# Two-layer block: attention with state-space mixing, short convolution, gated feed-forward layers

A Trainium2 kernel in Tile, and a series of changes to it. Each change is traced through the code, then its result is given.

The kernel keeps the residual `xt` in SBUF and runs a hybrid attention and state-space layer, a feed-forward, a short convolution and a second feed-forward that uses seven products per tile. Weights arrive by DMA in the order of `self.plan`; `split` turns each into a high and a low part, and `mm3` adds three matmuls per product into PSUM. `take`, `get` and `release` walk the plan with at most three large pieces held. After the first ones, modulation vectors are made by the generator `ada_rest`, which `pump` advances one step at a time between matmuls, while `tick` starts the normalisation jobs in `self.due` after a set number of matmul columns. From the first `project` on, TensorE follows program order, and the dependencies recorded per tile order the other engines.

## The inputs

The reference program's inputs, by name, type and shape:

~~~text
x: float32 [1, 512, 1024]
c: float32 [1, 1024]
ctx: float32 [1, 256, 1024]
c_ctx: float32 [1024]
ada_w: float32 [2, 1024, 6144]
ada_b: float32 [2, 6144]
norm_mix: float32 [2, 1024]
norm_ffn: float32 [2, 1024]
ffn_w_gate: float32 [2, 1024, 2816]
ffn_w_up: float32 [2, 1024, 2816]
ffn_w_down: float32 [2, 2816, 1024]
hy_w_in: float32 [1, 1024, 2064]
hy_q_norm: float32 [1, 64]
hy_k_norm: float32 [1, 64]
hy_conv_w: float32 [1, 3, 768]
hy_conv_b: float32 [1, 768]
hy_dt_bias: float32 [1, 2, 8]
hy_a_log: float32 [1, 2, 8]
hy_d_skip: float32 [1, 8]
hy_ssm_norm: float32 [1, 512]
hy_w_out: float32 [1, 1024, 1024]
sc_w_in: float32 [1, 1024, 3072]
sc_conv_w: float32 [1, 3, 1024]
sc_w_out: float32 [1, 1024, 1024]
final_norm: float32 [1024]
~~~

## The kernel

This version passes the check below. Parts that the changes do not touch are left out, as marked.

~~~python
from contextlib import ExitStack
import numpy as np
import concourse.bass as bass
from concourse import mybir
F32 = mybir.dt.float32
F32R = mybir.dt.float32r
I32 = mybir.dt.int32
AF = mybir.ActivationFunctionType
ALU = mybir.AluOpType
AX = mybir.AxisListType
PSUM = bass.MemoryType.PSUM
P = 128
D = 1024
KC = D // P
T = 512
TC = 256
NF = 22
EPS = 1e-6
NEG = -1e30
RS_C1, RS_C2 = 0.703952253, 2.38924456
RS_K = (8.0 / 3 / RS_C1) ** 2
CHUNKS = 6
VEC = {}
# ... lines 24 to 28 left out
NVEC = _at
ROW = {"dt_bias": (0, 16), "a_log": (16, 16), "q_norm": (32, 64), "k_norm": (96, 64)}
NROW = 160
CON = {"ident": (0, 0), "ones": (0, 128), "fold": (0, 256), "pick": (0, 384), "tri_le": (1, 0), "tri_ge": (1, 128),
       "cos": (2, 0), "sin": (2, 128)}
CAT = (0, 388, 644, 900)
NCON = CAT[-1]
SEVEN = (1,)
GROUPS = ((0, 5), (5, 10), (10, 14), (14, 18), (18, 22))
QUARTERS = 5
def steps():
    out = [("A", 0), ("A", 1), ("A", 2), None]
    for f in range(NF):
        out += [("A", f)] * (f > 2) + [("B", f), ("C", f)]
        out += [("D", g) for g in range(len(GROUPS) - 1) if GROUPS[g][1] == f]
    return out
class Pair:
    def __init__(self, pool, name, nk, n=T):
        self.n = n
        self.tiles = [pool.tile([P, n // TC, nk, TC], F32R, name=f"{name}_{x}") for x in ("hi", "lo")]
    def at(self, k, e=None):
        return [a[:, :, k, :] if e is None else a[:, e, k, :] for a in self.tiles]
    def tok(self, k, c):
        return [a[:, c // 2, k, (c % 2) * P:(c % 2) * P + P] for a in self.tiles]
class Hidden:
    def __init__(self, pool):
        self.pool, self.tiles = pool, {}
    def new(self, f):
        n = max(b - a for a, b in GROUPS) + 1
        self.tiles[f] = [self.pool.tile([P, 2, TC], F32R, name=f"ffn_h_{x}", tag=f"ffn_h_{x}", bufs=n)
                         for x in ("hi", "lo")]
        return self.tiles[f]
    def at(self, f, e=None):
        return [a if e is None else a[:, e] for a in self.tiles[f]]
class Shifted:
    def __init__(self, of, by):
        self.of, self.by = of, by
    def at(self, k, e=None):
        return self.of.at(k + self.by, e)
def halves(ap):
    return ap.rearrange("p (a b) -> p a b", a=2)
class Block:
    def __init__(self, ctx, tc, t):
        self.ctx, self.tc, self.nc, self.t = ctx, tc, tc.nc, t
        self.queue = []
        self.due = []
        self.plan, self.used = [], 0
        for q in range(4):
            self.plan.append((t["w_kvd"][:, 2 * q:2 * q + 2, :], 544))
        for q in range(4):
            self.plan.append((t["w_q"][:, 2 * q:2 * q + 2, :], 1024))
        for j in range(10):
            self.plan.append((t["w_f"][j], 1024))
        self.plan += [(t["w_o"][d], 1024) for d in range(KC)]
        self.made, self.freed, self.pieces = 0, 0, []
        for i in range(2):
            if i == 1:
                self.plan += [(t["w_sc"][j, x], 1024) for j in range(KC) for x in (1, 2, 0)]
                self.plan += [(t["w_so"][d], 1024) for d in range(KC)]
            if i in SEVEN:
                raw = {}
                for x in steps():
                    if x is not None:
                        self.plan += self.prepare(raw, i, *x)
            else:
                for f in range(NF):
                    self.plan += [(t["w_gu"][i, f, x], 1024) for x in range(2)]
                    self.plan += [self.down(i, d, g) for g in range(len(GROUPS) - 1) if f == GROUPS[g][1]
                                  for d in range(KC)]
            self.plan += [self.down(i, d, len(GROUPS) - 1) for d in range(KC)]
    def down(self, i, d, g):
        lo, hi = GROUPS[g]
        return self.t["w_dn"][i, d, :, lo:hi, :], P * (hi - lo)
    def prepare(self, raw, i, kind, f):
        nc, t = self.nc, self.t
        if kind == "D":
            return [self.down(i, d, f) for d in range(KC)]
        def first():
            st = raw[f] = self.wp.tile([P, 1024], F32, name="wst", tag="wst", bufs=3)
            nc.sync.dma_start(out=st, in_=t["w_gu"][i, f, 0])
            return self.rounded(self.wp, "whi", "wlo", 3, st)
        def sums():
            a1, a2 = raw[f], self.sv.tile([P, 1024], F32, name="wsu", tag="wsu", bufs=2)
            nc.sync.dma_start(out=a2, in_=t["w_gu"][i, f, 1])
            h = slice(0, 512), slice(512, 1024)
            st = self.sv.tile([P, 1024], F32, name="wsa", tag="wsa", bufs=1)
            s3, s4 = (self.sv.tile([P, 512], F32, name=x, tag=x, bufs=n) for x, n in (("ws3", 1), ("ws4", 2)))
            nc.gpsimd.tensor_tensor(st[:, h[1]], a2[:, h[0]], a2[:, h[1]], ALU.add)
            nc.gpsimd.tensor_tensor(st[:, h[0]], st[:, h[1]], a1[:, h[0]], ALU.subtract)
            nc.gpsimd.tensor_tensor(s3, a1[:, h[0]], a2[:, h[0]], ALU.subtract)
            nc.gpsimd.tensor_tensor(s4, a1[:, h[1]], st[:, h[0]], ALU.subtract)
            raw[f] = s3, s4, a2[:, h[1]]
            return self.rounded(self.wp, "whi", "wlo", 3, st)
        def small(x):
            return lambda: self.rounded(self.sv, "qhi", "qlo", QUARTERS, raw[f][x])
        return {"A": [first], "B": [sums, small(0)], "C": [small(1), small(2)]}[kind]
    def rounded(self, pool, hi, lo, bufs, src):
        n = src.shape[-1]
        w = [pool.tile([P, n], F32R, name=x, tag=x, bufs=bufs) for x in (hi, lo)]
        self.split(*w, src)
        return w, n
    def pool(self, name, bufs=1, **kw):
        return self.ctx.enter_context(self.tc.tile_pool(name=name, bufs=bufs, **kw))
    def pump(self, n, queue=None):
        queue = self.queue if queue is None else queue
        while n > 0 and queue:
            try:
                next(queue[0])
                n -= 1
            except StopIteration:
                queue.pop(0)
    def split(self, hi, lo, src):
        nc = self.nc
        nc.scalar.copy(hi, src)
        nc.vector.tensor_tensor(lo, src, hi.bitcast(F32), ALU.subtract)
    def feed(self):
        while self.made < len(self.plan):
            x = self.plan[self.made]
            large = sum(1 for w, n in self.pieces[self.freed:] if n > 512)
            if large >= 3 or len(self.pieces) - self.freed - large >= QUARTERS:
                return
            self.pieces.append(x() if callable(x) else self.weight(*x))
            self.made += 1
    def take(self, ahead=2):
        n = self.used
        self.used += 1
        self.release(n + ahead - 2)
        return self.pieces[n][0]
    def get(self):
        self.feed()
        self.used += 1
        return self.pieces[self.used - 1][0]
    def release(self, n):
        for x in range(self.freed, n):
            self.pieces[x] = None, self.pieces[x][1]
        self.freed = max(self.freed, n)
        self.feed()
    def weight(self, src, n):
        nc = self.nc
        st = self.wp.tile([P, 1024], F32, name="wst", tag="wst", bufs=3)
        nc.sync.dma_start(out=st[:, :n], in_=src)
        hi, lo = (self.wp.tile([P, 1024], F32R, name=x, tag=x, bufs=3) for x in ("whi", "wlo"))
        self.split(hi[:, :n], lo[:, :n], st[:, :n])
        return (hi, lo), 1024
    def mm3(self, out, a, b, start, stop):
        nc = self.nc
        nc.tensor.matmul(out, lhsT=a[0], rhs=b[0], start=start, stop=False)
        nc.tensor.matmul(out, lhsT=a[0], rhs=b[1], start=False, stop=False)
        nc.tensor.matmul(out, lhsT=a[1], rhs=b[0], start=False, stop=stop)
        if self.due:
            self.tick(3 * int(np.prod(out.shape[1:])))
    def tick(self, cols):
        while self.due:
            job, left = self.due[0]
            if left > cols:
                self.due[0] = (job, left - cols)
                return
            cols -= left
            wait = next(job, None)
            if wait is None:
                self.due.pop(0)
            else:
                self.due[0] = (job, wait)
    def flush(self, n=0):
        while len(self.due) > n:
            self.tick(1 << 30)
    def rsqrt(self, pool, ss, n, mean, eps):
        nc = self.nc
        v, y, t, q = (pool.tile([P, n], F32, name=f"rs_{x}", tag=f"rs_{x}{n}", bufs=2) for x in "vytq")
# ... lines 198 to 207 left out
    def vec(self, name, i=0, n=None):
        at, m = VEC[name]
        return self.vecs[:, at + i:at + i + (m - i if n is None else n)]
    def row(self, name):
        at, m = ROW[name]
        return self.rows[:, at:at + m]
    def con(self, name, n=128):
        x, at = CON[name]
        return self.cons[x][:, at:at + n]
    def setup(self):
# ... lines 218 to 223 left out
        self.vecs = cp.tile([P, NVEC], F32, name="vecs")
        self.cons = [cp.tile([P, CAT[1]], F32, name="cons0")]
# ... lines 226 to 228 left out
        self.sc = cp.tile([P, 2, KC], F32, name="silu_c")
        cc = self.vecs[:, 0:16].rearrange("p (a b) -> p a b", a=2)
        th = cp.tile([P, 2, KC], F32, name="silu_t")
# ... lines 232 to 234 left out
        self.mod = cp.tile([P, 2, 6, KC], F32, name="mod")
        self.cmod = cp.tile([P, 2, KC], F32, name="cmod")
        self.gsc = cp.tile([P, 2, 2, KC], F32, name="gsc")
        self.cgsc = cp.tile([P, KC], F32, name="cgsc")
        self.red = cp.tile([P, 12, 16], F32, name="ada_red")
    def psA(self, shape=(P, 512)):
        return self.ps.tile(list(shape), F32, name="psA", tag="A", bufs=3)
    def psV(self, shape=(P, 512)):
        return self.ps.tile(list(shape), F32, name="psV", tag="V", bufs=1)
    def psS(self):
        return self.ps.tile([P, 1024], F32, name="psS", tag="S", bufs=2)
    def strips(self, ps, w, lhsT, first, last):
        for i in range(2):
            for h in range(2):
                g = 32 * (2 * i + h)
                self.nc.tensor.matmul(ps[g:g + 32, 0:256], lhsT=lhsT[i], rhs=w[:, i, 256 * h:256 * h + 256],
                                      start=first, stop=last)
    def ada_first(self, pool, jobs):
        nc, t = self.nc, self.t
        scw = pool.tile([P, KC, 2, 16], F32, name="silu_w")
# ... lines 255 to 257 left out
        for n, j in enumerate((0, 2, 1, 3)):
            part, half = j // 2, j % 2
            ps = self.psS()[:, 0:512]
            for q in range(4):
                w = pool.tile([P, 2, 512], F32, name="adaw", tag="adaw", bufs=12)
# ... lines 263 to 266 left out
            r = pool.tile([P, 256], F32, name="strip_r", tag="strip_r", bufs=2)
# ... lines 268 to 280 left out
    def ada_rest(self, pool, layer, parts, acc=None, bufs=2, tag=None):
        nc, t = self.nc, self.t
        np_ = len(parts)
        step = 2 if tag is None else 1
        for n, part in enumerate(parts):
            for j in range(2):
                if acc is None:
                    a, tr = (pool.tile([P, 512], F32, name=x, tag=x, bufs=1) for x in ("ada_acc", "ada_tr"))
                else:
                    a, tr = acc
                for k in range(0, KC, step):
                    if pool is not None:
                        w = pool.tile([P, step, 512], F32, name="ada_st", tag=tag or "ada_st", bufs=bufs)
                    else:
                        w = halves(self.wp.tile([P, 1024], F32, name="wst", tag="wst", bufs=3))
                    nc.sync.dma_start(out=w, in_=t["ada"][layer, part * 2 + j, :, k:k + step, :])
                    for i in range(step):
                        c = self.sc[:, 0, k + i:k + i + 1]
                        if k + i == 0:
                            nc.vector.tensor_scalar(a, w[:, i], c, None, ALU.mult)
                        else:
                            nc.vector.scalar_tensor_tensor(a, w[:, i], c, a, ALU.mult, ALU.add)
                    if k < KC - step:
                        yield
                nc.vector.transpose(tr, a)
                nc.vector.tensor_reduce(self.red[:, 2 * n + j], tr.rearrange("p (b i) -> p b i", i=32), AX.X, ALU.add)
                yield
        ps = self.psA((P, 2 * np_, 4, 4))
        nc.tensor.matmul(ps, lhsT=self.con("fold"), rhs=self.red[:, 0:2 * np_], start=True, stop=True)
        m = self.mod[:, layer, parts[0]:parts[0] + np_, :]
        b = self.vec("ada_b", layer * 48 + parts[0] * 8, 8 * np_)
        for q in range(4):
            r = slice(32 * q, 32 * q + 32)
            nc.vector.tensor_tensor(m[r].rearrange("p a (b c) -> p (a b) c", b=2), ps[r, :, :, q],
                                    b[r].rearrange("p (a c) -> p a c", c=4), ALU.add)
        for part in parts:
            if part in (1, 4):
                g = self.vec("norm_mix" if part == 1 else "norm_ffn", layer * 8, 8)
                nc.vector.scalar_tensor_tensor(self.gsc[:, layer, part // 4], self.mod[:, layer, part], 1.0, g,
                                               ALU.add, ALU.mult)
        yield
    def stats(self, pool, xt, n, groups=1, eng=None):
# ... lines 323 to 327 left out
        for g in range(groups):
            acc = None
            for k in range(g * per, g * per + per):
                sq = pool.tile([P, n], F32, name="sq", tag=f"sq{n}", bufs=3)
# ... lines 332 to 344 left out
    def bcast(self, r, nt, groups=1):
        out = []
        for g in range(groups):
            rb = self.psA((P, nt * P))
            for i in range(nt):
                self.nc.tensor.matmul(rb[:, i * P:(i + 1) * P],
                                      lhsT=r[:, g * nt + i:g * nt + i + 1].broadcast_to([P, P]),
                                      rhs=self.ident, start=True, stop=True)
            out.append(rb)
        return out
    def square(self, xt, d, e):
# ... lines 356 to 358 left out
        if d == 0:
            self.acc = pool.tile([P, T], F32, name="sq_acc", tag="sq_acc", bufs=1)
            nc.scalar.activation(self.acc, xt[:, 0], AF.Square)
            return
        sq = pool.tile([P, n], F32, name="sq", tag=f"sq{n}", bufs=2)
# ... lines 364 to 367 left out
    def renorm(self, terms, use):
        nc = self.nc
        yield 3500
        ss = self.psV((P, 2))
        for i in range(2):
            for x in terms:
                nc.tensor.matmul(ss[:, i:i + 1], lhsT=x[:, i * P:(i + 1) * P], rhs=self.con("ones", 1),
                                 start=(x is terms[0]), stop=(x is terms[1]))
        r = self.rsqrt(self.np, ss, 2, 1.0 / D, EPS)
        yield 8500
        use(self.bcast(r, 2)[0])
    def hybrid(self):
        nc, tc, t = self.nc, self.tc, self.t
        h = self.act
        hcp = tc.tile_pool(name="ctx_h", bufs=1, side="right")
        hp = hcp.__enter__()
        hc = Pair(hp, "hc", KC, TC)
        with tc.tile_pool(name="start", bufs=1) as sp:
            ct = sp.tile([P, KC, TC], F32, name="ctxT")
            xt = sp.tile([P, KC, T], F32, name="xT0")
            def load(a, src):
                for k in range(0, KC, 4):
                    nc.sync.dma_start(out=a[:, k:k + 4], in_=t[src][:, k:k + 4])
            def spread(ss, n):
                r = self.rsqrt(sp, ss, n // P, 1.0 / D, EPS)
                rb = sp.tile([P, n], F32, name="rb", tag=f"rb{n}")
                nc.scalar.copy(rb, self.bcast(r, n // P)[0])
                return rb
            both = ((ct, TC, nc.gpsimd), (xt, T, nc.vector))
            def begin():
                rows = [self.stats(sp, a, n, eng=eng) for a, n, eng in both]
                for (a, n, eng), ss in zip(both, rows):
                    rb = spread(ss, n)
                    for k in range(KC):
                        eng.tensor_tensor(a[:, k], a[:, k], rb, ALU.mult)
            def weights():
                self.feed()
            load(ct, "ctxT")
            load(xt, "xT")
            for half in self.ada_first(sp, {(0, 0): begin, (2, 0): weights}):
                for k in range(4 * half, 4 * half + 4):
                    for a, n, eng in both:
                        x = a is xt
                        g, s = (self.gsc[:, 0, 0], self.mod[:, 0, 0]) if x else (self.cgsc, self.cmod[:, 0])
                        u = sp.tile([P, n], F32, name="mod_u", tag=f"mod_u{n}", bufs=3)
# ... lines 413 to 417 left out
        with tc.tile_pool(name="mix", bufs=1) as mp:
            return self.mixer(mp, h, hc, hcp)
    def mixer(self, mp, h, hc, hcp):
        nc, tc, t = self.nc, self.tc, self.t
        kt = [mp.tile([P, 768], F32R, name=f"kt{g}") for g in range(2)]
        vz = mp.tile([P, CHUNKS, 2, 192], F32, name="vz")
        nc.gpsimd.memset(vz, 1.0)
        dt = mp.tile([P, CHUNKS, 16], F32, name="dt")
        qd = mp.tile([P, 4, 8, 2, 64], F32, name="qd")
        self.xd = {}
        scm = tc.tile_pool(name="ssm", bufs=1)
        sm = scm.__enter__()
        ppm = tc.tile_pool(name="proj", bufs=1, side="right")
        pp = ppm.__enter__()
        self.rows = pp.tile([P, NROW], F32, name="rows")
        nc.sync.dma_start(out=self.rows, in_=t["rows"])
        for x, pool in ((1, mp), (2, pp)):
            self.cons.append(pool.tile([P, CAT[x + 1] - CAT[x]], F32, name=f"cons{x}"))
# ... lines 436 to 446 left out
        ssk = pp.tile([P, CHUNKS, 2], F32, name="ssk")
        ssq = pp.tile([P, 4, 8], F32, name="ssq")
        kn = pp.tile([P, CHUNKS, 2, 64], F32, name="kn")
        qn = qd[:, :, :, 0, :]
        for c in range(CHUNKS):
            k3 = kv[c][:, 0:128].rearrange("p (a b) -> p a b", a=2)
            sq = pp.tile([P, 2, 64], F32, name="ksq", tag="ksq", bufs=2)
# ... lines 454 to 467 left out
        for c in range(4):
            q3 = qp[c].rearrange("p (a b) -> p a b", a=8)
            sq = pp.tile([P, T], F32, name="cs_a", tag="cs_a512", bufs=2).rearrange("p (a b) -> p a b", a=8)
# ... lines 471 to 474 left out
        xf = sm.tile([P, 4, T], F32, name="xf")
        zf = sm.tile([P, 4, T], F32, name="zf")
        bf = sm.tile([P, T], F32, name="bf")
        cf = sm.tile([P, T], F32, name="cf")
        xtok = sm.tile([P, CHUNKS, T], F32, name="xtok")
        btok = sm.tile([P, CHUNKS, 2, 2, 64], F32, name="btok")
        sd = {"xtok": xtok, "btok": btok, "hin": [sm.tile([P, 512], F32, name=f"hin{c}") for c in range(4)]}
        self.ssd_decay(mp, dt, sd)
        cw = sm.tile([P, 24], F32, name="half_conv")
        at = VEC["conv_w"][0]
        nc.vector.tensor_scalar(cw, self.vecs[:, at:at + 24], 0.5, None, ALU.mult)
        def feature(j, pool, tag):
# ... lines 487 to 495 left out
            if j < 6:
# ... lines 497 to 499 left out
                if pc is not None:
                    dc = pool.tile([P, TC], F32, name="ctx_f", tag="ctx_f", bufs=1)
                    self.conv_silu(pool, dc, pc, cw, j, TC)
                    self.to_tok(j, dc, 0, 2, xtok, btok)
            else:
                th = pool.tile([P, 4, P], F32, name="cs_t", tag=tag, bufs=2).rearrange("p a b -> p (a b)")
# ... lines 506 to 516 left out
        scm2 = tc.tile_pool(name="ssm2", bufs=1, reuse_waits="tile")
        sm = scm2.__enter__()
        apm = tc.tile_pool(name="attn", bufs=1, side="right", reuse_waits="tile")
# ... lines 520 to 536 left out
    def heads_prep(self, mp, pp, ssk, ssq, kn, qn, kt, qd):
# ... lines 538 to 543 left out
        for nm in ("k_norm", "q_norm"):
            g = self.row(nm)
            tt = pp.tile([P, 4, 4, 32], F32, name=nm + "_tab")
# ... lines 547 to 550 left out
        for c in range(CHUNKS):
            kd = pp.tile([P, 2, 2, 64], F32, name="kd", tag="kd", bufs=1)
# ... lines 553 to 576 left out
    def rope(self, pool, dst, src, tab, nh):
# ... lines 578 to 581 left out
        for i, j in ((0, 1), (2, 3)):
            u = pool.tile([P, nh, 32], F32, name="rp_u", tag=f"rp_u{nh}", bufs=2)
            v = pool.tile([P, nh, 32], F32, name="rp_v", tag=f"rp_v{nh}", bufs=2)
# ... lines 585 to 590 left out
    def conv_silu(self, pool, dst, ps, cw, j, n):
        nc = self.nc
        acc = pool.tile([P, n], F32, name="cs_a", tag=f"cs_a{n}", bufs=n // 256)
        th = pool.tile([P, n], F32, name="cs_t", tag=f"cs_t{n}", bufs=n // 256)
        nc.scalar.activation(acc, ps, AF.Identity, bias=cw[:, 18 + j:19 + j], scale=cw[:, 6 + j:7 + j])
        nc.vector.scalar_tensor_tensor(acc[:, 1:n], ps[:, 0:n - 1], cw[:, j:j + 1], acc[:, 1:n], ALU.mult, ALU.add)
        nc.vector.scalar_tensor_tensor(acc[:, 0:n - 1], ps[:, 1:n], cw[:, 12 + j:13 + j], acc[:, 0:n - 1],
                                       ALU.mult, ALU.add)
        nc.scalar.activation(th, acc, AF.Tanh)
        nc.vector.scalar_tensor_tensor(dst, th, 1.0, acc, ALU.add, ALU.mult)
# ... lines 601 to 613 left out
    def ssd_decay(self, mp, dt, sd):
        nc, tc = self.nc, self.tc
        f96 = lambda n: mp.tile([P, CHUNKS, 16], F32, name=n)
        aneg = mp.tile([P, 16], F32, name="aneg")
# ... lines 618 to 645 left out
        dhi = mp.tile([P, CHUNKS, 16], F32R, name="dta_hi")
        dlo = mp.tile([P, CHUNKS, 16], F32R, name="dta_lo")
        self.split(dhi, dlo, dta)
        sd.update(wd=wd, dec=dec, dta=(dhi, dlo))
    def ssd_masks(self, mp, sd):
        nc = self.nc
        tri = mp.tile([P, 6, P], F32R, name="tri")
        band = mp.tile([P, 192], F32R, name="band")
# ... lines 654 to 664 left out
    def ssd_states(self, sp, sd, c, dirs, tag):
        nc = self.nc
        out = []
        for g in range(2):
            xw = sp.tile([P, 512], F32, name="xw", tag=tag, bufs=2).rearrange("p (a b c) -> p a b c", a=2, b=4)
# ... lines 670 to 711 left out
    def ssd(self, mp, sm, m, dt, xf, zf, bf, cf, sd, feature):
        nc, tc = self.nc, self.tc
        hin, xtok = sd["hin"], sd["xtok"]
        cdup = [sm.tile([P, T], F32, name=f"cdup{g}") for g in range(2)]
# ... lines 716 to 718 left out
        spm = tc.tile_pool(name="chunk", bufs=1, reuse_waits="tile")
        sp = spm.__enter__()
        def advance(a, b):
            for f, t, e in ((a, a + 1, 0), (b, b - 1, 1)):
                self.ssd_advance(sd, hin[t], hin[f], self.ssd_states(sp, sd, 2 + f, (e,), "da"), 2 + f, e)
# ... lines 724 to 742 left out
        with tc.tile_pool(name="gate", bufs=1) as sp:
# ... lines 744 to 749 left out
            for j in range(4):
                u = sp.tile([P, T], F32, name="yu", tag="yu", bufs=2)
# ... lines 752 to 754 left out
    def ssd_unit(self, sp, c, g, dt, sd, bf, cf, cdup, xf, y):
# ... lines 756 to 763 left out
        for e, nm in enumerate(("tri_le", "tri_ge")):
# ... lines 765 to 767 left out
            for i, d in enumerate(sd["dta"]):
                w = sp.tile([P, 4, P], F32R, name="da", tag="da", bufs=2)
# ... lines 770 to 776 left out
        cbs = sp.tile([P, P], F32, name="cbs", tag="cbs", bufs=2)
        nc.scalar.copy(cbs, cb)
        ce = sp.tile([P, 4, P], F32, name="ce", tag="ce", bufs=2)
        nc.scalar.activation(ce, ep, AF.Exp)
        lx = sp.tile([P, 2, 4, P], F32, name="lx", tag="lx", bufs=2)
# ... lines 782 to 800 left out
    def attn_prep(self, ap, qd, k1, n, ones):
# ... lines 802 to 805 left out
        q1, q2 = (ap.tile([P, T], F32R, name=x, tag=x, bufs=2) for x in ("q1", "q2"))
# ... lines 807 to 810 left out
        mx = ap.tile([P, 4], F32, name="mx", tag="mx", bufs=2)
        dm = ap.tile([P, 4, P], F32R, name="dm", tag="dm", bufs=1)
# ... lines 813 to 823 left out
    def attn_head(self, ap, q, kt, vz, u, hh):
# ... lines 825 to 828 left out
        def scores(c):
            s = self.psS()
            for a in range(2):
                ks = slice((c + a) * P, (c + a + 1) * P)
                for x in range(2):
                    nc.tensor.matmul(s[:, a * T:a * T + T], lhsT=kt[x][:, ks], rhs=q[x], start=(x == 0), stop=(x == 1))
            es[c] = ap.tile([P, 2, T], F32, name="ex", tag="ex", bufs=2)
            nc.scalar.activation(es[c].rearrange("p a b -> p (a b)"), s, AF.Exp, scale=0.125)
        def values(c):
            e = es.pop(c)
            for a in range(2):
                kc = c + a + 2 if c < 4 else c + a - 4
                nc.tensor.matmul(av, lhsT=vz[:, kc, vs], rhs=e[:, a], start=(c + a == 0), stop=(c + a == CHUNKS - 1))
# ... lines 842 to 854 left out
    def attention(self, ap, m, qd, kt, vz, ones):
        nc = self.nc
        kt = [(k, ap.tile([P, 768], F32R, name=f"kn{g}")) for g, k in enumerate(kt)]
# ... lines 858 to 872 left out
        for n in range(8):
            if n % 2 == 0:
                u = [ap.tile([P, T], F32, name=x, tag=x, bufs=1) for x in ("ao", "as")]
# ... lines 876 to 887 left out
            if n % 2:
                rt = ap.tile([P, 16, 32], F32, name="rt", tag="rt", bufs=1)
                flat = rt.rearrange("p a b -> p (a b)")
                nc.vector.transpose(flat, u[1])
                rs = ap.tile([P, 16], F32, name="rs", tag="rs", bufs=1)
# ... lines 893 to 895 left out
                nc.vector.tensor_tensor(u[0], u[0], u[1], ALU.mult)
                self.split(*m.at(n // 2), halves(u[0]))
            q = qn
            if n < 6:
# ... lines 900 to 903 left out
            yield
    def project(self, xt, m, gate, between, nk=KC, order=None, tail=1, lead=0, more=True):
        nc = self.nc
        order = list(range(nk)) if order is None else order
        def load(ahead=2):
            out = {}
            for k0 in range(0, nk, KC):
                w = self.take(ahead - k0 // KC)
                for k in range(k0, min(k0 + KC, nk)):
                    out[k] = [a[:, (k - k0) * P:(k - k0 + 1) * P] for a in w]
            return out
        def accumulate(d, w, e=None, ps=None, ks=order):
            ts = slice(0, T) if e is None else slice(TC * e, TC * e + TC)
            ps = self.psA()[:, ts] if ps is None else ps
            for k in ks:
                self.mm3(ps, w[k], m.at(k, e), k == order[0], k == order[-1])
            if ks[-1] != order[-1]:
                return ps
            nc.vector.scalar_tensor_tensor(xt[:, d, ts], ps, gate[:, d:d + 1], xt[:, d, ts], ALU.mult, ALU.add)
            terms = self.square(xt, d, e)
            if not more:
                nc.scalar.activation(xt[:, d, ts], xt[:, d, ts], AF.Copy, scale=self.vec("final", d, 1))
            return terms
        if lead:
            ws = [load(2 - d) for d in range(lead)]
            part = [accumulate(d, ws[d], ks=order[:-1]) for d in range(lead)]
            for d in range(lead):
                accumulate(d, ws[d], ps=part[d], ks=order[-1:])
        for d in range(lead, KC - tail):
            accumulate(d, load())
            self.pump(3)
        ws = [load(2 - i) for i in range(tail)]
        for e in range(2):
            for i, d in enumerate(range(KC - tail, KC)):
                terms = accumulate(d, ws[i], e)
            job = self.renorm(terms, lambda rb, e=e: between(e, rb))
            self.due.append((job, next(job)))
    def entry(self, xt, i, j):
        nc = self.nc
        gsc, sh = self.gsc[:, i, j, :], self.mod[:, i, 3 * j, :]
        seven = j == 1 and i in SEVEN
        def affine(u, k, eng):
            if eng is nc.scalar:
                nc.scalar.activation(u, u, AF.Identity, bias=sh[:, k:k + 1], scale=gsc[:, k:k + 1])
            else:
                eng.tensor_scalar(u, u, gsc[:, k:k + 1], sh[:, k:k + 1], ALU.mult, ALU.add)
        def split(dst, u, eng):
            nc.scalar.copy(dst[0], u)
            eng.tensor_tensor(dst[1], u, dst[0].bitcast(F32), ALU.subtract)
        def run(e, rb):
            ts = slice(TC * e, TC * e + TC)
            if seven and e:
                return combine(rb)
            for k in range(KC):
                u = self.np.tile([P, TC], F32, name="nm_u", tag="nm_u", bufs=3) if not seven else self.u0[:, k]
                nc.vector.tensor_tensor(u, xt[:, k, ts], rb, ALU.mult)
                affine(u, k, (nc.scalar, nc.vector)[k % 2])
                split(self.act.at(k, e), u, (nc.vector, nc.gpsimd)[k % 2])
        def combine(rb):
            for k in range(4):
                u = []
                for x in (k, k + 4):
                    u.append(self.np.tile([P, TC], F32, name="nm_u", tag="nm_u", bufs=3))
                    nc.vector.tensor_tensor(u[-1], xt[:, x, TC:], rb, ALU.mult)
                    affine(u[-1], x, nc.scalar)
                t1, t4 = self.u0[:, k], self.u0[:, k + 4]
                t2 = self.np.tile([P, TC], F32, name="nm_t", tag="nm_t", bufs=2)
                nc.vector.tensor_tensor(t1, u[0], t1, ALU.subtract)
                nc.vector.tensor_tensor(t2, u[1], t1, ALU.subtract)
                split(self.sums(0, k), t2, nc.vector)
                split(self.act.at(k, 1), t1, nc.vector)
                nc.gpsimd.tensor_tensor(u[0], u[1], u[0], ALU.subtract)
                split(self.sums(1, k), u[0], nc.gpsimd)
                split(self.act.at(k + 4, 1), u[1], nc.vector)
                nc.gpsimd.tensor_tensor(t4, t4, t2, ALU.subtract)
                split(self.sums(2, k), t4, nc.gpsimd)
        return run
    def sums(self, x, k):
        return [a[:, x, k, :] for a in self.tsum]
    def together(self, jobs, e):
        nc = self.nc
        for k in range(KC):
            hi, lo = self.act.at(k, e)
            for out, w in jobs:
                for a in w:
                    nc.tensor.matmul(out, lhsT=a[:, k * P:(k + 1) * P], rhs=hi, start=(k == 0 and a is w[0]), stop=False)
            for out, w in jobs:
                nc.tensor.matmul(out, lhsT=w[0][:, k * P:(k + 1) * P], rhs=lo, start=False, stop=(k == KC - 1))
            self.tick(9 * TC)
    def ffn(self, i, xt, after, bg=None):
        nc, tc, t = self.nc, self.tc, self.t
        gate = self.mod[:, i, 5, :]
        with tc.tile_pool(name=f"ffn{i}", bufs=1) as fp:
            hid = Hidden(fp)
            if bg is not None:
                self.queue.append(bg(fp))
            def down(g):
                for d in range(KC):
                    w = self.take()
                    ps = self.psA()
                    lo, hi = GROUPS[g]
                    for k in range(lo, hi):
                        c = slice((k - lo) * P, (k - lo + 1) * P)
                        self.mm3(ps, [a[:, c] for a in w], hid.at(k), k == lo, k == hi - 1)
                    nc.vector.scalar_tensor_tensor(xt[:, d], ps, gate[:, d:d + 1], xt[:, d], ALU.mult, ALU.add)
                    self.pump(1)
            (self.gated_seven if i in SEVEN else self.gated)(fp, hid, down)
            lo, hi = GROUPS[-1]
            self.project(xt, Shifted(hid, lo), gate, after, hi - lo, lead=3 * (i in SEVEN), more=(i == 0))
            self.pump(1000)
    def gated(self, fp, hid, down):
        nc = self.nc
        def up(gu, x, w):
            for k in range(KC):
                self.mm3(gu[:, x], [a[:, k * P:(k + 1) * P] for a in w], self.act.at(k), k == 0, k == KC - 1)
        def finish(f, gu):
            sg = fp.tile([P, T], F32, name="sg", tag="sg", bufs=3)
            nc.scalar.activation(sg, gu[:, 0], AF.Silu)
            nc.vector.tensor_tensor(sg, sg, gu[:, 1], ALU.mult)
            self.split(*hid.new(f), halves(sg))
        def banks():
            return self.psS().rearrange("p (a b) -> p a b", a=2)
        g0, g1 = banks(), banks()
        first = [(g0, 0, self.take(2)), (g0, 1, self.take(1)), (g1, 0, self.take(0))]
        self.flush(1)
        for e in range(2):
            self.together([(halves(gu[:, x])[:, e], w) for gu, x, w in first], e)
            self.flush()
        finish(0, g0)
        up(g1, 1, self.take())
        finish(1, g1)
        for f in range(2, NF):
            gu = banks()
            for x in range(2):
                up(gu, x, self.take())
                if f > 1:
                    self.pump(3)
            finish(f, gu)
            for g in range(len(GROUPS) - 1):
                if GROUPS[g][1] == f:
                    down(g)
    def gated_seven(self, fp, hid, down):
        nc = self.nc
        half = lambda w, x: [a[:, 512 * x:512 * x + 512] for a in w]
        b11 = lambda k: self.act.at(k, 0)
        b21 = lambda k: self.act.at(k + 4, 0)
        t1 = lambda k: self.act.at(k, 1)
        b22 = lambda k: self.act.at(k + 4, 1)
        t2, t3, t4 = (lambda k, x=x: self.sums(x, k) for x in range(3))
        live = {}
        def product(out, w, b):
            for k in range(4):
                self.mm3(out, [a[:, k * P:(k + 1) * P] for a in w], b(k), k == 0, k == 3)
        def add(out, a, b):
            nc.vector.tensor_tensor(out, a, b, ALU.add)
        def step(kind, f):
            self.release(self.used)
            if kind == "A":
                p = self.get()
                ps = self.psA((P, 2, TC))
                cs = fp.tile([P, 4, TC], F32, name="seven", tag="seven", bufs=3)
                product(ps[:, 0], half(p, 0), b11)
                nc.scalar.copy(cs[:, 2], ps[:, 0])
                product(ps[:, 1], half(p, 1), b21)
                add(cs[:, 0], ps[:, 1], cs[:, 2])
                live[f] = cs
            elif kind == "B":
                cs = live[f]
                ps = self.psS().rearrange("p (a b) -> p a b", a=4)
                p, q = self.get(), self.get()
                product(ps[:, 0], half(p, 0), t2)
                add(cs[:, 2], ps[:, 0], cs[:, 2])
                product(ps[:, 2], q, t3)
                add(cs[:, 3], ps[:, 2], cs[:, 2])
                product(ps[:, 1], half(p, 1), t1)
                z = ps[:, 1]
                add(cs[:, 1:3], z[:, None].broadcast_to([P, 2, TC]), cs[:, 2:4])
            else:
                cs = live.pop(f)
                ps = self.psA((P, 2, TC))
                p, q = self.get(), self.get()
                product(ps[:, 0], p, b22)
                product(ps[:, 1], q, t4)
                add(cs[:, 1:4:2], ps, cs[:, 1:4:2])
                g = cs[:, 0:2]
                nc.scalar.activation(g, g, AF.Silu)
                for e in range(2):
                    nc.vector.tensor_tensor(g[:, e], g[:, e], cs[:, 3 - e], ALU.mult)
                hi, lo = hid.new(f)
                nc.scalar.copy(hi, g)
                nc.gpsimd.tensor_tensor(lo, g, hi.bitcast(F32), ALU.subtract)
            self.release(self.used)
        self.flush(1)
        for n, x in enumerate(steps()):
# ... lines 1098 to 1100 left out
                down(x[1])
            else:
                step(*x)
                if n > 3:
                    self.pump(2 if x[1] < 6 and x[0] != "B" else 1)
    def shortconv(self, xt, after):
        nc, tc, t = self.nc, self.tc, self.t
        with tc.tile_pool(name="sconv", bufs=1) as fp:
            m = Pair(fp, "sconv_h", KC)
            acc = [self.u0[:, x:x + 2].rearrange("p a b -> p (a b)") for x in (4, 6)]
            self.queue.append(self.ada_rest(fp, 1, (3, 4, 5), acc, bufs=2, tag="ada_st"))
            self.flush(1)
            for j in range(KC):
                ps = [self.psA() for _ in range(2)] + [self.psS()[:, 0:512]]
                ws = [self.take(2 - x) for x in range(3)]
                if j == 0:
                    for e in range(2):
                        self.together([(halves(p)[:, e], w) for p, w in zip(ps, ws)], e)
                        self.flush()
                else:
                    for p, w in zip(ps, ws):
                        for k in range(KC):
                            self.mm3(p, [a[:, k * P:(k + 1) * P] for a in w], self.act.at(k), k == 0, k == KC - 1)
                gc, acc = (self.u0[:, x:x + 2].rearrange("p a b -> p (a b)") for x in (0, 2))
                nc.scalar.copy(gc, ps[0])
                nc.vector.tensor_tensor(gc, gc, ps[1], ALU.mult)
                w = [self.vec("sc_conv", 8 * q + j, 1) for q in range(3)]
                nc.scalar.activation(acc, gc, AF.Copy, scale=w[1])
                nc.vector.scalar_tensor_tensor(acc[:, 1:T], gc[:, 0:T - 1], w[0], acc[:, 1:T], ALU.mult, ALU.add)
                nc.vector.scalar_tensor_tensor(acc[:, 0:T - 1], gc[:, 1:T], w[2], acc[:, 0:T - 1], ALU.mult, ALU.add)
                nc.vector.tensor_tensor(acc, acc, ps[2], ALU.mult)
                self.split(*m.at(j), halves(acc))
                self.pump(7)
            self.pump(1000)
            self.project(xt, m, self.mod[:, 1, 2, :], after, tail=3)
    def run(self):
        nc, tc, t = self.nc, self.tc, self.t
        self.setup()
        m = self.hybrid()
        with tc.tile_pool(name="xres", bufs=1) as xp, ExitStack() as es:
            xt = xp.tile([P, KC, T], F32, name="xT")
            self.np = xp
            self.sv = xp
            self.u0 = xp.tile([P, KC, TC], F32, name="u_first")
            self.tsum = [xp.tile([P, 3, 4, TC], F32R, name=f"tsum_{x}") for x in ("hi", "lo")]
            for k in range(KC):
                nc.sync.dma_start(out=xt[:, k], in_=t["xT"][:, k])
            es.enter_context(tc.manual_schedule(engines={mybir.EngineType.PE}))
            self.project(xt, m, self.mod[:, 0, 2, :], self.entry(xt, 0, 1), order=(0, 1, 2, 4, 5, 6, 7, 3),
                         tail=3, lead=3)
            def late(fp):
                acc = [self.u0[:, x:x + 2].rearrange("p a b -> p (a b)") for x in (0, 2)]
                yield from self.ada_rest(fp, 0, (5,), acc, bufs=2, tag="ada_st")
                yield from self.ada_rest(fp, 1, range(3), acc, bufs=2, tag="ada_st")
            def final(e, rb):
                ts = slice(TC * e, TC * e + TC)
                rc = xp.tile([P, TC], F32, name="nm_u", tag="nm_u", bufs=3)
                nc.scalar.copy(rc, rb)
                for k in range(KC):
                    eng, r = (nc.gpsimd, rc) if k in (2, 5) else (nc.vector, rb)
                    eng.tensor_tensor(xt[:, k, ts], xt[:, k, ts], r, ALU.mult)
                    if k % 2:
                        nc.sync.dma_start(out=t["out"][:, k - 1:k + 1, ts], in_=xt[:, k - 1:k + 1, ts])
            self.ffn(0, xt, self.entry(xt, 1, 0), late)
            self.shortconv(xt, self.entry(xt, 1, 1))
            self.ffn(1, xt, final)
            self.flush()
def _cols(v):
    v = np.asarray(v).reshape(-1)
    return v.reshape(-1, P).T
def _tiles(w, n):
    k, m = w.shape
    return w.reshape(k // P, P, m // n, n).transpose(2, 1, 0, 3)
def _layout(i):
# ... lines 1175 to 1179 left out
    a["xT"] = f["x"][0].T.reshape(KC, P, T).transpose(1, 0, 2)
    a["ctxT"] = f["ctx"][0].T.reshape(KC, P, TC).transpose(1, 0, 2)
    kv = np.concatenate([w[:, 512:640][:, hp(2)], w[:, 640:768], w[:, 2048:2064]], axis=1)
    a["w_kvd"] = kv.reshape(KC, P, 272).transpose(1, 0, 2)
# ... lines 1184 to 1197 left out
    r = np.concatenate([f["hy_dt_bias"][0].reshape(-1), f["hy_a_log"][0].reshape(-1), f["hy_q_norm"][0][even],
                        f["hy_k_norm"][0][even]])
    a["rows"] = np.broadcast_to(r[None], (P, NROW))
    con = np.zeros((P, NCON), np.float32)
    q = np.arange(P)
# ... lines 1203 to 1222 left out
def kernel(**inputs):
    import concourse.bacc as _bacc
    import concourse.tile as _tile
    from concourse.bass_utils import run_bass_kernel_spmd as _run
    arrays = _layout(inputs)
    nc = _bacc.Bacc("TRN2", target_bir_lowering=False, num_devices=1)
    t = {k: nc.dram_tensor(k, v.shape, mybir.dt.from_np(v.dtype), kind="ExternalInput").ap() for k, v in arrays.items()}
    t["out"] = nc.dram_tensor("out", (P, KC, T), F32, kind="ExternalOutput").ap()
    with _tile.TileContext(nc, schedule_with_timeline_sim=True) as tc:
        with ExitStack() as ctx:
            Block(ctx, tc, t).run()
# ... lines 1234 to 1237 left out
~~~

## The check

Each version is built for the chip and then run in the instruction-level simulator with its race detector on. The run must end, and the outputs must be finite and agree with the reference within bounds. A version can fail by a data race (a PSUM bank conflict among them), a semaphore race, a deadlock, NaN or inf, wrong values, a read of memory that it has not written, or a refusal by the build. The simulator fills memory that was never written with NaN and refuses most reads of bytes that still belong to an earlier tile. Tile gives a tile its slot at its first write; tiles of one tag take their slots in the order in which the code first writes them, while other ready work may be reordered; a deadlock over slots is found when the kernel is built.

## Change 1, to the kernel above

~~~diff
--- before.py
+++ after.py
@@ -1107,8 +1107,6 @@
         nc, tc, t = self.nc, self.tc, self.t
         with tc.tile_pool(name="sconv", bufs=1) as fp:
             m = Pair(fp, "sconv_h", KC)
-            acc = [self.u0[:, x:x + 2].rearrange("p a b -> p (a b)") for x in (4, 6)]
-            self.queue.append(self.ada_rest(fp, 1, (3, 4, 5), acc, bufs=2, tag="ada_st"))
             self.flush(1)
             for j in range(KC):
                 ps = [self.psA() for _ in range(2)] + [self.psS()[:, 0:512]]
@@ -1130,8 +1128,6 @@
                 nc.vector.scalar_tensor_tensor(acc[:, 0:T - 1], gc[:, 1:T], w[2], acc[:, 0:T - 1], ALU.mult, ALU.add)
                 nc.vector.tensor_tensor(acc, acc, ps[2], ALU.mult)
                 self.split(*m.at(j), halves(acc))
-                self.pump(7)
-            self.pump(1000)
             self.project(xt, m, self.mod[:, 1, 2, :], after, tail=3)
     def run(self):
         nc, tc, t = self.nc, self.tc, self.t
@@ -1151,7 +1147,7 @@
             def late(fp):
                 acc = [self.u0[:, x:x + 2].rearrange("p a b -> p (a b)") for x in (0, 2)]
                 yield from self.ada_rest(fp, 0, (5,), acc, bufs=2, tag="ada_st")
-                yield from self.ada_rest(fp, 1, range(3), acc, bufs=2, tag="ada_st")
+                yield from self.ada_rest(fp, 1, range(6), acc, bufs=2, tag="ada_st")
             def final(e, rb):
                 ts = slice(TC * e, TC * e + TC)
                 rc = xp.tile([P, TC], F32, name="nm_u", tag="nm_u", bufs=3)
~~~

The modulation parts 3 to 5 of layer 1 move from a background job in `shortconv` into `late` under the first `ffn`, and `shortconv` loses its pump calls. Two things are to be checked: whether `self.red` and the `psA` tile in `ada_rest` hold all columns of six parts, and whether `late` has written `mod` and `gsc` of layer 1 before `entry` or `project` reads them.

`self.red` is `[P, 12, 16]`. With `range(6)`, `n` runs from 0 to 5 and `2 * n + j` from 0 to 11, so `self.red[:, 0:2 * np_]` reads exactly the twelve columns written. `self.psA((P, 2 * np_, 4, 4))` holds 12 × 16 = 192 floats, 768 bytes of a 2 KiB bank. The slice of `ada_b` starts at 48 and takes 48 columns, ending at 96, where the old call's 72 + 24 also ended. Six parts fit everywhere.

`m` now covers `mod[:, 1, 0:6]`, and parts 1 and 4 fill both rows of `gsc[:, 1]`. `late` takes 17 + 97 = 114 steps, and the first `ffn` ends with `self.pump(1000)`, after which none is left. Before that line, `project` ticks only 4 × 768 = 3072 columns after queueing its first `renorm`, fewer than the 3500 it waits for. So `entry(xt, 1, 0)` first reads in `self.flush(1)` of `shortconv`, after every write. The gate `self.mod[:, 1, 2, :]` and `entry(xt, 1, 1)` come later still. The queue is empty there, so the deleted pumps would advance nothing, and `gc, acc = ...` binds `acc` itself.

Verdict: it passes the check.

Result: the version passed the check.

## Change 2, on top of change 1

~~~diff
--- before.py
+++ after.py
@@ -34,12 +34,12 @@
 CAT = (0, 388, 644, 900)
 NCON = CAT[-1]
 SEVEN = (1,)
-GROUPS = ((0, 5), (5, 10), (10, 14), (14, 18), (18, 22))
+GROUPS = ((0, 4), (4, 8), (8, 12), (12, 17), (17, 22))
 QUARTERS = 5
 def steps():
-    out = [("A", 0), ("A", 1), ("A", 2), None]
-    for f in range(NF):
-        out += [("A", f)] * (f > 2) + [("B", f), ("C", f)]
+    out = [("A", 0), ("A", 1), ("A", 2), None, ("B", 0), ("B", 1), ("C", 0), ("B", 2), ("C", 1), ("A", 3), ("C", 2)]
+    for f in range(3, NF):
+        out += [("B", f)] + [("A", f + 1)] * (f + 1 < NF) + [("C", f)]
         out += [("D", g) for g in range(len(GROUPS) - 1) if GROUPS[g][1] == f]
     return out
 class Pair:
@@ -1009,7 +1009,7 @@
                     self.pump(1)
             (self.gated_seven if i in SEVEN else self.gated)(fp, hid, down)
             lo, hi = GROUPS[-1]
-            self.project(xt, Shifted(hid, lo), gate, after, hi - lo, lead=3 * (i in SEVEN), more=(i == 0))
+            self.project(xt, Shifted(hid, lo), gate, after, hi - lo, more=(i == 0))
             self.pump(1000)
     def gated(self, fp, hid, down):
         nc = self.nc
@@ -1036,7 +1036,7 @@
             gu = banks()
             for x in range(2):
                 up(gu, x, self.take())
-                if f > 1:
+                if f > 3:
                     self.pump(3)
             finish(f, gu)
             for g in range(len(GROUPS) - 1):
@@ -1051,47 +1051,49 @@
         b22 = lambda k: self.act.at(k + 4, 1)
         t2, t3, t4 = (lambda k, x=x: self.sums(x, k) for x in range(3))
         live = {}
-        def product(out, w, b):
+        def product(out, w, b, start):
             for k in range(4):
-                self.mm3(out, [a[:, k * P:(k + 1) * P] for a in w], b(k), k == 0, k == 3)
-        def add(out, a, b):
-            nc.vector.tensor_tensor(out, a, b, ALU.add)
+                self.mm3(out, [a[:, k * P:(k + 1) * P] for a in w], b(k), start and k == 0, k == 3)
+        def temp(name):
+            return fp.tile([P, TC], F32, name=name, tag=name, bufs=2)
         def step(kind, f):
             self.release(self.used)
             if kind == "A":
+                if f == 2:
+                    b = [self.psA() for _ in range(2)]
+                else:
+                    b = self.psS()
+                    b = [b[:, 0:512], b[:, 512:1024]]
+                x, w, z = b[0][:, 0:256], b[1][:, 0:256], b[1][:, 256:512]
+                sg = fp.tile([P, T], F32, name="sg", tag="sg", bufs=3)
                 p = self.get()
-                ps = self.psA((P, 2, TC))
-                cs = fp.tile([P, 4, TC], F32, name="seven", tag="seven", bufs=3)
-                product(ps[:, 0], half(p, 0), b11)
-                nc.scalar.copy(cs[:, 2], ps[:, 0])
-                product(ps[:, 1], half(p, 1), b21)
-                add(cs[:, 0], ps[:, 1], cs[:, 2])
-                live[f] = cs
+                product(x, half(p, 0), b11, True)
+                s1 = temp("seven_1")
+                nc.scalar.copy(s1, x)
+                product(w, half(p, 1), b21, True)
+                nc.vector.tensor_tensor(sg[:, 0:TC], w, s1, ALU.add)
+                live[f] = x, z, sg
             elif kind == "B":
-                cs = live[f]
-                ps = self.psS().rearrange("p (a b) -> p a b", a=4)
+                x, z, sg = live[f]
                 p, q = self.get(), self.get()
-                product(ps[:, 0], half(p, 0), t2)
-                add(cs[:, 2], ps[:, 0], cs[:, 2])
-                product(ps[:, 2], q, t3)
-                add(cs[:, 3], ps[:, 2], cs[:, 2])
-                product(ps[:, 1], half(p, 1), t1)
-                z = ps[:, 1]
-                add(cs[:, 1:3], z[:, None].broadcast_to([P, 2, TC]), cs[:, 2:4])
+                product(x, half(p, 0), t2, False)
+                v, c22 = temp("seven_2"), temp("seven_3")
+                nc.scalar.copy(v, x)
+                product(z, half(p, 1), t1, True)
+                product(x, q, t3, False)
+                nc.scalar.copy(c22, x)
+                nc.vector.tensor_tensor(c22, z, c22, ALU.add)
+                live[f] = x, z, sg, v, c22
             else:
-                cs = live.pop(f)
-                ps = self.psA((P, 2, TC))
+                x, z, sg, v, c22 = live.pop(f)
                 p, q = self.get(), self.get()
-                product(ps[:, 0], p, b22)
-                product(ps[:, 1], q, t4)
-                add(cs[:, 1:4:2], ps, cs[:, 1:4:2])
-                g = cs[:, 0:2]
-                nc.scalar.activation(g, g, AF.Silu)
-                for e in range(2):
-                    nc.vector.tensor_tensor(g[:, e], g[:, e], cs[:, 3 - e], ALU.mult)
-                hi, lo = hid.new(f)
-                nc.scalar.copy(hi, g)
-                nc.gpsimd.tensor_tensor(lo, g, hi.bitcast(F32), ALU.subtract)
+                product(z, p, b22, False)
+                nc.vector.tensor_tensor(sg[:, TC:T], z, v, ALU.add)
+                nc.scalar.activation(sg, sg, AF.Silu)
+                product(x, q, t4, False)
+                nc.vector.tensor_tensor(sg[:, TC:T], sg[:, TC:T], c22, ALU.mult)
+                nc.vector.tensor_tensor(sg[:, 0:TC], sg[:, 0:TC], x, ALU.mult)
+                self.split(*hid.new(f), halves(sg))
             self.release(self.used)
         self.flush(1)
         for n, x in enumerate(steps()):
@@ -1101,8 +1103,8 @@
                 down(x[1])
             else:
                 step(*x)
-                if n > 3:
-                    self.pump(2 if x[1] < 6 and x[0] != "B" else 1)
+                if n > 12:
+                    self.pump(2)
     def shortconv(self, xt, after):
         nc, tc, t = self.nc, self.tc, self.t
         with tc.tile_pool(name="sconv", bufs=1) as fp:
@@ -1119,7 +1121,7 @@
                     for p, w in zip(ps, ws):
                         for k in range(KC):
                             self.mm3(p, [a[:, k * P:(k + 1) * P] for a in w], self.act.at(k), k == 0, k == KC - 1)
-                gc, acc = (self.u0[:, x:x + 2].rearrange("p a b -> p (a b)") for x in (0, 2))
+                gc, acc = (self.u0[:, x + 2 * (j % 2):x + 2 * (j % 2) + 2].rearrange("p a b -> p (a b)") for x in (0, 4))
                 nc.scalar.copy(gc, ps[0])
                 nc.vector.tensor_tensor(gc, gc, ps[1], ALU.mult)
                 w = [self.vec("sc_conv", 8 * q + j, 1) for q in range(3)]
~~~

The seven-product step keeps its running sums in PSUM, `steps()` and `GROUPS` are reordered, `gated` pumps only from `f > 3`, and `shortconv` alternates slices of `u0`. Two things are to be checked: whether the sums in `x` and `z` survive every later `product` in their banks, and whether `late` has written `mod[:, 0, 5]` before the first `down(0)` reads it as `gate`.

`x` lies alone in the bank `b[0]`; `w` and `z` share `b[1]`. The only starting product in `b[0]` is the first one of step "A", so `t2`, `t3` and `t4` add to `x`. In `b[1]`, `z` starts in step "B", after `w` is complete and read, and step "C" adds to it. By the Trainium skill's page "PSUM — Partial Sum Buffer", a starting matmul clears the written bits of its bank in the 32-partition quadrants that it writes, and the stop flag has no observable effect on hardware. On hardware both sums survive.

`GROUPS[0]` now ends at 4, so `gated` calls `down(0)` after `finish(4, gu)`. With `if f > 3`, `f` = 2 and 3 pump nothing and `f` = 4 pumps 2 × 3 = 6 steps. In `late`, `ada_rest(fp, 0, (5,), ...)` yields 8 times for each `j`, and writes `mod[:, 0, 5]` in its 17th step.

`down(0)` reads `gate[:, d:d + 1]` at `d = 0` after 6 steps and at `d = 7` after 13. The 17th step comes at `f` = 5. All eight additions therefore read `mod[:, 0, 5]` before it is written.

Verdict: it reads memory that it has not written, or goes out of bounds.

Result: the version read memory that it had not written, or went out of bounds.

~~~text
RuntimeError: Attempt to read data for sbuf tensor mod_78 (id: 12) accessed memory that's uninitialized
~~~

## Change 3, on top of change 1

~~~diff
--- before.py
+++ after.py
@@ -34,12 +34,12 @@
 CAT = (0, 388, 644, 900)
 NCON = CAT[-1]
 SEVEN = (1,)
-GROUPS = ((0, 5), (5, 10), (10, 14), (14, 18), (18, 22))
+GROUPS = ((0, 4), (4, 8), (8, 12), (12, 17), (17, 22))
 QUARTERS = 5
 def steps():
-    out = [("A", 0), ("A", 1), ("A", 2), None]
-    for f in range(NF):
-        out += [("A", f)] * (f > 2) + [("B", f), ("C", f)]
+    out = [("A", 0), ("A", 1), ("A", 2), None, ("B", 0), ("B", 1), ("C", 0), ("B", 2), ("C", 1), ("A", 3), ("C", 2)]
+    for f in range(3, NF):
+        out += [("B", f)] + [("A", f + 1)] * (f + 1 < NF) + [("C", f)]
         out += [("D", g) for g in range(len(GROUPS) - 1) if GROUPS[g][1] == f]
     return out
 class Pair:
@@ -1009,7 +1009,7 @@
                     self.pump(1)
             (self.gated_seven if i in SEVEN else self.gated)(fp, hid, down)
             lo, hi = GROUPS[-1]
-            self.project(xt, Shifted(hid, lo), gate, after, hi - lo, lead=3 * (i in SEVEN), more=(i == 0))
+            self.project(xt, Shifted(hid, lo), gate, after, hi - lo, more=(i == 0))
             self.pump(1000)
     def gated(self, fp, hid, down):
         nc = self.nc
@@ -1051,47 +1051,49 @@
         b22 = lambda k: self.act.at(k + 4, 1)
         t2, t3, t4 = (lambda k, x=x: self.sums(x, k) for x in range(3))
         live = {}
-        def product(out, w, b):
+        def product(out, w, b, start, stop):
             for k in range(4):
-                self.mm3(out, [a[:, k * P:(k + 1) * P] for a in w], b(k), k == 0, k == 3)
-        def add(out, a, b):
-            nc.vector.tensor_tensor(out, a, b, ALU.add)
+                self.mm3(out, [a[:, k * P:(k + 1) * P] for a in w], b(k), start and k == 0, stop and k == 3)
+        def temp(name):
+            return fp.tile([P, TC], F32, name=name, tag=name, bufs=2)
         def step(kind, f):
             self.release(self.used)
             if kind == "A":
+                if f == 2:
+                    b = [self.psA() for _ in range(2)]
+                else:
+                    b = self.psS()
+                    b = [b[:, 0:512], b[:, 512:1024]]
+                x, w, z = b[0][:, 0:256], b[1][:, 0:256], b[1][:, 256:512]
+                sg = fp.tile([P, T], F32, name="sg", tag="sg", bufs=3)
                 p = self.get()
-                ps = self.psA((P, 2, TC))
-                cs = fp.tile([P, 4, TC], F32, name="seven", tag="seven", bufs=3)
-                product(ps[:, 0], half(p, 0), b11)
-                nc.scalar.copy(cs[:, 2], ps[:, 0])
-                product(ps[:, 1], half(p, 1), b21)
-                add(cs[:, 0], ps[:, 1], cs[:, 2])
-                live[f] = cs
+                product(x, half(p, 0), b11, True, False)
+                s1 = temp("seven_1")
+                nc.scalar.copy(s1, x)
+                product(w, half(p, 1), b21, True, True)
+                nc.vector.tensor_tensor(sg[:, 0:TC], w, s1, ALU.add)
+                live[f] = x, z, sg
             elif kind == "B":
-                cs = live[f]
-                ps = self.psS().rearrange("p (a b) -> p a b", a=4)
+                x, z, sg = live[f]
                 p, q = self.get(), self.get()
-                product(ps[:, 0], half(p, 0), t2)
-                add(cs[:, 2], ps[:, 0], cs[:, 2])
-                product(ps[:, 2], q, t3)
-                add(cs[:, 3], ps[:, 2], cs[:, 2])
-                product(ps[:, 1], half(p, 1), t1)
-                z = ps[:, 1]
-                add(cs[:, 1:3], z[:, None].broadcast_to([P, 2, TC]), cs[:, 2:4])
+                product(x, half(p, 0), t2, False, False)
+                v, c22 = temp("seven_2"), temp("seven_3")
+                nc.scalar.copy(v, x)
+                product(z, half(p, 1), t1, True, False)
+                product(x, q, t3, False, False)
+                nc.scalar.copy(c22, x)
+                nc.vector.tensor_tensor(c22, z, c22, ALU.add)
+                live[f] = x, z, sg, v, c22
             else:
-                cs = live.pop(f)
-                ps = self.psA((P, 2, TC))
+                x, z, sg, v, c22 = live.pop(f)
                 p, q = self.get(), self.get()
-                product(ps[:, 0], p, b22)
-                product(ps[:, 1], q, t4)
-                add(cs[:, 1:4:2], ps, cs[:, 1:4:2])
-                g = cs[:, 0:2]
-                nc.scalar.activation(g, g, AF.Silu)
-                for e in range(2):
-                    nc.vector.tensor_tensor(g[:, e], g[:, e], cs[:, 3 - e], ALU.mult)
-                hi, lo = hid.new(f)
-                nc.scalar.copy(hi, g)
-                nc.gpsimd.tensor_tensor(lo, g, hi.bitcast(F32), ALU.subtract)
+                product(z, p, b22, False, True)
+                nc.vector.tensor_tensor(sg[:, TC:T], z, v, ALU.add)
+                nc.scalar.activation(sg, sg, AF.Silu)
+                product(x, q, t4, False, True)
+                nc.vector.tensor_tensor(sg[:, TC:T], sg[:, TC:T], c22, ALU.mult)
+                nc.vector.tensor_tensor(sg[:, 0:TC], sg[:, 0:TC], x, ALU.mult)
+                self.split(*hid.new(f), halves(sg))
             self.release(self.used)
         self.flush(1)
         for n, x in enumerate(steps()):
@@ -1101,8 +1103,8 @@
                 down(x[1])
             else:
                 step(*x)
-                if n > 3:
-                    self.pump(2 if x[1] < 6 and x[0] != "B" else 1)
+                if n > 10:
+                    self.pump(3)
     def shortconv(self, xt, after):
         nc, tc, t = self.nc, self.tc, self.t
         with tc.tile_pool(name="sconv", bufs=1) as fp:
@@ -1119,7 +1121,7 @@
                     for p, w in zip(ps, ws):
                         for k in range(KC):
                             self.mm3(p, [a[:, k * P:(k + 1) * P] for a in w], self.act.at(k), k == 0, k == KC - 1)
-                gc, acc = (self.u0[:, x:x + 2].rearrange("p a b -> p (a b)") for x in (0, 2))
+                gc, acc = (self.u0[:, x + 2 * (j % 2):x + 2 * (j % 2) + 2].rearrange("p a b -> p (a b)") for x in (0, 4))
                 nc.scalar.copy(gc, ps[0])
                 nc.vector.tensor_tensor(gc, gc, ps[1], ALU.mult)
                 w = [self.vec("sc_conv", 8 * q + j, 1) for q in range(3)]
@@ -1147,7 +1149,7 @@
             def late(fp):
                 acc = [self.u0[:, x:x + 2].rearrange("p a b -> p (a b)") for x in (0, 2)]
                 yield from self.ada_rest(fp, 0, (5,), acc, bufs=2, tag="ada_st")
-                yield from self.ada_rest(fp, 1, range(6), acc, bufs=2, tag="ada_st")
+                yield from self.ada_rest(fp, 1, range(3), acc, bufs=2, tag="ada_st")
             def final(e, rb):
                 ts = slice(TC * e, TC * e + TC)
                 rc = xp.tile([P, TC], F32, name="nm_u", tag="nm_u", bufs=3)
~~~

The seven-product step accumulates in PSUM with explicit start and stop flags, `steps()` and `GROUPS` are reordered, and `late` covers `range(3)` of layer 1. Two things are to be checked: whether `mod[:, 1, 3:6]` and `gsc[:, 1, 1]` are written before `entry(xt, 1, 1)` and `ffn(1, ...)` read them, and whether `x` and `z` keep their partial sums across the `product` calls.

In the version it starts from, `range(6)` in `late` makes `mod[:, 1, 3:6]` and `gsc[:, 1, 1]`. With `range(3)`, `parts[0]` is 0 and `np_` is 3, so `m` is `mod[:, 1, 0:3]`, and of `part in (1, 4)` only 1 occurs, which fills `gsc[:, 1, 0]`. `shortconv` queues no job for the other parts.

`entry(xt, 1, 1)` takes `sh` from `mod[:, 1, 3]`. The `project` of `shortconv` queues its first `renorm` after `e = 0`; the waits are 3500 + 8500 = 12000 columns. At `e = 1` three tiles of eight `mm3` calls tick 768 columns each, so the 16th call, at 12288, starts `run(0, rb)`. There `affine(u, 0, nc.scalar)` reads `bias=sh[:, k:k + 1]`, a column of `mod` with no writer; its scale from `gsc[:, 1, 1]` has none either.

On hardware `x` and `z` are sound. `x` is alone in its bank and starts once; `z` starts in "B" after `w` is read, and "C" adds. The Trainium skill's page "PSUM — Partial Sum Buffer" says that hardware allows a synchronised read inside a group. The read of `mod` comes first, before the second `ffn`.

Verdict: it reads memory that it has not written, or goes out of bounds.

Result: the version read memory that it had not written, or went out of bounds.

~~~text
RuntimeError: Attempt to read data for sbuf tensor mod_78 (id: 12) accessed memory that's uninitialized
~~~

## Change 4, to the kernel above

~~~diff
--- before.py
+++ after.py
@@ -1077,7 +1077,8 @@
                 add(cs[:, 3], ps[:, 2], cs[:, 2])
                 product(ps[:, 1], half(p, 1), t1)
                 z = ps[:, 1]
-                add(cs[:, 1:3], z[:, None].broadcast_to([P, 2, TC]), cs[:, 2:4])
+                add(cs[:, 1], z, cs[:, 2])
+                add(cs[:, 2], z, cs[:, 3])
             else:
                 cs = live.pop(f)
                 ps = self.psA((P, 2, TC))
~~~

The single broadcast addition that closes step "B" of `gated_seven` becomes two additions, one into `cs[:, 1]` and one into `cs[:, 2]`. Two things are to be checked: whether the old `cs[:, 2]` is read into `cs[:, 1]` before the second addition overwrites it, and whether `z`, `cs[:, 1]`, `cs[:, 2]` and `cs[:, 3]` hold what step "C" expects afterwards.

The first new addition reads `z` and `cs[:, 2]` and writes `cs[:, 1]`. The second reads `z` and `cs[:, 3]` and writes `cs[:, 2]`. Both are VectorE instructions in that program order, and the write of `cs[:, 2]` is a recorded write-after-read dependency on the first. The old `cs[:, 2]` therefore reaches `cs[:, 1]` before it is replaced.

`z` is `ps[:, 1]`, complete after `product(ps[:, 1], half(p, 1), t1)`. Neither addition writes `ps`, so both see the same 256 columns. Each has one PSUM input and one SBUF input; the Trainium skill's page "PSUM — Partial Sum Buffer" allows a VectorE instruction one tensor input from PSUM.

Afterwards `cs[:, 1]` is `z` plus the old `cs[:, 2]`, `cs[:, 2]` is `z` plus `cs[:, 3]`, and `cs[:, 3]` is untouched, the three values that the broadcast form defines. Step "C" adds its two products to indices 1 and 3 through `cs[:, 1:4:2]`, applies `AF.Silu` to indices 0 and 1, and multiplies index 0 by 3 and 1 by 2. Every operand is in place.

Verdict: it passes the check.

Result: the version passed the check.

## Change 5, to the kernel above

~~~diff
--- before.py
+++ after.py
@@ -1009,7 +1009,7 @@
                     self.pump(1)
             (self.gated_seven if i in SEVEN else self.gated)(fp, hid, down)
             lo, hi = GROUPS[-1]
-            self.project(xt, Shifted(hid, lo), gate, after, hi - lo, lead=3 * (i in SEVEN), more=(i == 0))
+            self.project(xt, Shifted(hid, lo), gate, after, hi - lo, more=(i == 0))
             self.pump(1000)
     def gated(self, fp, hid, down):
         nc = self.nc
~~~

The last `project` of the second `ffn` no longer starts three output tiles ahead, and accumulates each one fully in turn. Two things are to be checked: whether `take()` and `release` hand out the `w_dn` pieces in plan order without freeing one still to be read, and whether the `psA` slots and the last `hid` tiles become available in the new matmul order.

The plan ends with `self.down(i, d, len(GROUPS) - 1)` for `d` from 0 to 7, eight pieces of four k-tiles each. With `lead` at its default 0 and `tail=1`, `project` loads `d` = 0 to 6 in the loop and `d` = 7 for the tail, which is plan order. `take()` with `ahead=2` calls `self.release(n)`, dropping only pieces below `n`. The matmuls of piece `n - 1` stand in the program before that call. `feed` then holds at most pieces `n`, `n + 1` and `n + 2`, three for the three slots of `whi` and `wlo`. Piece 7 serves both values of `e`, with no `take` between them.

Each `accumulate` opens one `psA` tile, runs `k` = 0 to 3 with start at 0 and stop at 3, and reads it into `xt` before the next opens; the tag has 3 slots. `Shifted(hid, lo)` gives hidden tiles 18 to 21. They fit the 6 buffers, and no `hid.new` follows them. Tile 21 is first read at `k = 3` of `d = 0`. Its writers depend on the matmuls of step "C", which stand earlier in TensorE's order, so that wait closes no circle. `square` still meets `d == 0` first.

Verdict: it passes the check.

Result: the version passed the check.

## Change 6, to the kernel above

~~~diff
--- before.py
+++ after.py
@@ -1107,8 +1107,6 @@
         nc, tc, t = self.nc, self.tc, self.t
         with tc.tile_pool(name="sconv", bufs=1) as fp:
             m = Pair(fp, "sconv_h", KC)
-            acc = [self.u0[:, x:x + 2].rearrange("p a b -> p (a b)") for x in (4, 6)]
-            self.queue.append(self.ada_rest(fp, 1, (3, 4, 5), acc, bufs=2, tag="ada_st"))
             self.flush(1)
             for j in range(KC):
                 ps = [self.psA() for _ in range(2)] + [self.psS()[:, 0:512]]
~~~

The lines in `shortconv` that build `acc` from `u0` and queue `ada_rest` for parts 3, 4 and 5 of layer 1 are removed; its pump calls stay. Two things are to be checked: whether every later use of `acc` and `self.queue` in `shortconv` is still defined, and whether `mod[:, 1, 3:6]` and `gsc[:, 1, 1]` are written before `entry(xt, 1, 1)` and the second `ffn` read them.

The removed `acc` was an argument of the removed `ada_rest` call. Inside the loop, `gc, acc = (...)` binds the name for every `j` before its first use. `self.queue` is a list made in `__init__`, and `pump` runs `while n > 0 and queue`, so `self.pump(7)` and `self.pump(1000)` return at once when it is empty. Every name is defined.

The removed job took parts 3, 4 and 5 of layer 1: 3 × 16 + 1 = 49 steps, against 8 × 7 = 56 from the loop's pumps, so `mod[:, 1, 3:6]` and `gsc[:, 1, 1]` stood ready before `project`. What `late` computes for layer 1 is `range(3)`, that is `mod[:, 1, 0:3]` and `gsc[:, 1, 0]`.

`project` with `tail=3` queues `renorm` after `e = 0`. It waits for 3500 + 8500 = 12000 columns, and the 24 `mm3` calls of `e = 1` tick 768 each, so the 16th starts `run(0, rb)` of `entry(xt, 1, 1)`. Its first `affine` uses `bias=sh[:, k:k + 1]` from `mod[:, 1, 3]`, which has lost its writer. The gate `mod[:, 1, 5]` of the second `ffn` has lost it too, but is read later.

Verdict: it reads memory that it has not written, or goes out of bounds.

Result: the version read memory that it had not written, or went out of bounds.

~~~text
RuntimeError: Attempt to read data for sbuf tensor mod_78 (id: 12) accessed memory that's uninitialized
~~~
